# A change to a kernel

A Trainium2 kernel in raw Bass. Each change is traced through the code before it is run; then its result is given, and at the end why.

## The inputs

From the reference program:

~~~python
D_MODEL = 1024
BATCH = 1
SEQ = 512
DEPTH = 1
DEC_BATCH = 8
DEC_SEQ = 1
PAST_LEN = 1024
PAGE_SIZE = 128
HEAD_DIM = 64
POOL_WINDOWS = (2, 4, 8, 16)
POOL_WIDTH = D_MODEL // 4
POOL_GROUP = POOL_WIDTH // len(POOL_WINDOWS)
POOL_STATE = max(POOL_WINDOWS) - 1
NSA_WIDTH = D_MODEL // 2
NSA_HEADS = NSA_WIDTH // HEAD_DIM
NSA_KV_HEADS = 2
NSA_REP = NSA_HEADS // NSA_KV_HEADS
N_BRANCH = 3
CMP_BLOCK = 32
CMP_STRIDE = 16
CMP_HIDDEN = 2 * HEAD_DIM
SEL_BLOCK = 64
SEL_TOPK = 16
CMP_PER_SEL = SEL_BLOCK // CMP_STRIDE
WINDOW = 512
FORCE_BONUS = 1000.0
MEM_LEN = 256
MEM_WIDTH = D_MODEL - POOL_WIDTH - NSA_WIDTH
MEM_HEADS = 4
MEM_HEAD_DIM = MEM_WIDTH // MEM_HEADS
ROPE_DIM = HEAD_DIM // 4
ROPE_THETA = 500000.0
N_EXPERT_GROUPS = 4
EXPERTS_PER_GROUP = 8
TOP_K_INNER = 2
EXPERT_FF = 512
Q_BLOCK = 128
N_KV_SLOTS = 4
NSA_KV_WIDTH = N_BRANCH * 2 * NSA_KV_HEADS * HEAD_DIM
GATE_WIDTH = NSA_HEADS * N_BRANCH
EPS = 1e-6
~~~

The reference program's inputs, by name, type and shape:

~~~text
x_prompt: float32 [1, 512, 1024]
x_sample: float32 [8, 1, 1024]
cache_kv: float32 [1, 80, 128, 4, 2, 64]
cache_win: float32 [1, 8, 512, 2, 2, 64]
state_pool: float32 [1, 8, 15, 256]
cache_mem_kv: float32 [1, 8, 256, 2, 4, 64]
page_table: int32 [8, 8]
mem_prompt: float32 [1, 256, 1024]
g_attn: float32 [1, 1024]
w_in: float32 [1, 1024, 1816]
g_q: float32 [1, 64]
g_k: float32 [1, 3, 64]
pe_cmp: float32 [1, 2, 32, 64]
w_cmp1: float32 [1, 2, 2048, 128]
w_cmp2: float32 [1, 2, 128, 64]
w_pool: float32 [1, 4, 64, 64]
s_pool: float32 [1, 256]
g_mem: float32 [1, 1024]
w_mem_kv: float32 [1, 1024, 512]
g_mq: float32 [1, 64]
g_mk: float32 [1, 64]
g_mix: float32 [1, 1024]
w_out: float32 [1, 1024, 1024]
g_ffn: float32 [1, 1024]
w_router1: float32 [1, 1024, 4]
b_router1: float32 [1, 4]
w_router2: float32 [1, 1024, 4, 8]
b_router2: float32 [1, 4, 8]
w_gate: float32 [1, 4, 8, 1024, 512]
w_up: float32 [1, 4, 8, 1024, 512]
w_down: float32 [1, 4, 8, 512, 1024]
~~~

## The kernel

This version passes the check below. Parts that the changes do not touch are left out, as marked.

~~~python
from contextlib import ExitStack
import concourse.bass as bass
from concourse import mybir
F32 = mybir.dt.float32
BF16 = mybir.dt.bfloat16
I32 = mybir.dt.int32
U32 = mybir.dt.uint32
ALU = mybir.AluOpType
ACT = mybir.ActivationFunctionType
AX = mybir.AxisListType
P = 128
D = 1024
KD = D // P
# ... lines 14 to 18 left out
R, G = 4, 2
H = R * G
MEM = 256
MH = 4
# ... lines 23 to 41 left out
NEXP = 32
FF = 512
KF = FF // P
CAP = 64
NTOK = T + NB
NOVER = (2 * NTOK) // (CAP + 1)
NTILE = NEXP + NOVER
QMAX = (NTOK - 1) // CAP
UNIT = KD * FF
HALF = UNIT // 2
RING = 11
PARTS = 4 * KD * CAP + 2 * FF + D
# ... lines 54 to 61 left out
C_RG = C_ONE + P
C_S8 = C_RG + 64
C_BLK = C_S8 + NB
C_G4 = C_BLK + 14
C_E8 = C_G4 + 4
C_EI = C_E8 + 8
C_TOK = C_EI + 64
C_CAP = C_TOK + TILES + 1
# ... lines 70 to 76 stand in the diff
KEEP = [2 * (TILES + 1) * NEXP, NEXP, 2 * (TILES + 1), 2 * (TILES + 1), NEXP]
C_BAND = 0
C_PST = C_BAND + 12 * P
C_PDG = C_PST + 4 * NB
BW = C_PDG + 4 * NB
def constants():
    import numpy as np
    c = np.zeros((P, CW), np.float32)
    i = np.arange(P)
    c[:, C_ID:C_ID + P] = np.eye(P)
    c[:, C_CAUS:C_CAUS + P] = np.where(i[None, :] <= i[:, None], 0.0, NEG)
    for t in range(TILES):
        ok = (np.arange(32)[None, :] * 16 + 31 <= (t * P + i)[:, None]) & (np.arange(32) < NC_P)[None, :]
        c[:, C_CADD + 32 * t:C_CADD + 32 * t + 32] = np.where(ok, 0.0, NEG)
        c[:, C_CMUL + 32 * t:C_CMUL + 32 * t + 32] = ok
    inv = np.power(np.float32(500000.0), -np.arange(8, dtype=np.float32) * np.float32(2.0) / np.float32(16))
    for t in range(5):
        pos = (t * P + i if t < TILES else np.full(P, PAST)).astype(np.float32)
        ang = pos[:, None] * inv[None, :]
        c[:, C_COS + 8 * t:C_COS + 8 * t + 8] = np.cos(ang)
        c[:, C_SIN + 8 * t:C_SIN + 8 * t + 8] = np.sin(ang)
    bands = np.zeros((P, BW), np.float32)
    for w, win in enumerate(WINDOWS):
        tin, tout = i[:, None], i[None, :]
        eye = (tin == tout).astype(np.float32)
        own = ((tin <= tout) & (tout - tin < win)) / np.float32(win) - eye
        before = ((tout + P - tin < win) & (tout + P - tin > 0)) / np.float32(win)
        first = ((tin <= tout) & (tout - tin < win)) / np.minimum(tout + 1, win).astype(np.float32) - eye
# ... lines 105 to 113 left out
    c[:, C_ONE:C_ONE + P] = 1.0
    j = np.arange(64)
    c[:64, C_RG:C_RG + 64] = (j[:, None] // 8 == j[None, :] // 8) & (j[:, None] % 2 == j[None, :] % 2)
    c[:64, C_S8:C_S8 + NB] = j[:, None] // 8 == np.arange(NB)[None, :]
    c[:, C_BLK:C_BLK + 14] = np.arange(1, 15)
    c[:, C_G4:C_G4 + 4] = [4, 3, 2, 1]
    c[:, C_E8:C_E8 + 8] = np.arange(8, 0, -1)
    c[:, C_EI:C_EI + 64] = np.arange(64)
# ... lines 122 to 127 stand in the diff
            for b in range(4):
                c[32 * b + h, C_SEL + NB * (8 * u + h) + 4 * u + b] = 1.0
    return c, bands
class Chain:
    def __init__(self, eng, sem):
        self.eng, self.sem, self.n = eng, sem, 0
    def then(self, ins):
        self.n += 1
        ins.then_inc(self.sem, 1)
        self.eng.wait_ge(self.sem, self.n)
class Kernel:
# ... lines 139 to 142 left out
    def sb(self, name, shape, dt=F32, stack=None):
        return (stack or self.stack).enter_context(self.nc.sbuf_tensor(name, shape, dt))
    def sem(self, name, stack):
        self.n_sems += 1
        s = self.nc.alloc_semaphore(f"{name}_{self.n_sems}")
# ... lines 148 to 150 left out
    def close(self, stage):
        stage.close()
        self.nc.clear_and_free_semaphores(self.stage_sems)
        self.nc.all_engine_barrier()
        self.stage_sems = []
    def c(self, at, n, rows=P):
        return self.consts[0:rows, at:at + n]
# ... lines 158 to 163 left out
    def project(self):
        nc, I, O = self.nc, self.ins, self.outs
        st = ExitStack()
# ... lines 167 to 181 left out
        S = lambda n: self.sem(n, st)
# ... lines 183 to 254 left out
        def gpsimd(pool):
            pool.wait_ge(win_in, 64)
            src = I["cache_win"].rearrange("(b n) c -> b (n c)", b=NB)
            dst = O["win_s"].rearrange("(b n) c -> b (n c)", b=NB)
            w = (T - 1) * 256
            pool.dma_start(dst[:, 0:w].rearrange("b (a n) -> b a n", a=7), src[:, 256:256 + w].rearrange("b (a n) -> b a n", a=7)).then_inc(self.moved, 16)
            src = I["state_pool"].rearrange("(b n) c -> b (n c)", b=NB)
            dst = O["pool_s"].rearrange("(b n) c -> b (n c)", b=NB)
            pool.dma_start(dst[:, 0:(STATE - 1) * 256], src[:, 256:STATE * 256]).then_inc(self.moved, 16)
        def vector(dve):
# ... lines 265 to 279 left out
            def heads(t):
# ... lines 281 to 292 left out
                ch.then(nc.vector.tensor_tensor(b3, b3, gstat[0:r, t, 0:n].unsqueeze(2).broadcast_to([r, n, HD]), ALU.mult))
# ... lines 294 to 300 left out
                cos = self.c(C_COS + 8 * (t - first), 8, r).unsqueeze(1).broadcast_to([r, 14, 8])
                sin = self.c(C_SIN + 8 * (t - first), 8, r).unsqueeze(1).broadcast_to([r, 14, 8])
# ... lines 303 to 316 left out
        def scalar(act):
            def root(t):
                act.wait_ge(ms_ready, t + 1)
                nc.scalar.activation(stat[0:rows[t], t, 2:3], stat[0:rows[t], t, 1:2], ACT.Sqrt).then_inc(rms_ready, 1)
            def roots(t):
                n = groups(t)[1]
                act.wait_ge(gms_ready, t + 1)
                nc.scalar.activation(gstat[0:rows[t], t, 0:n], gstat[0:rows[t], t, 0:n], ACT.Sqrt).then_inc(grms_ready, 1)
            def take_x(t):
                act.wait_ge(xT_in_psum, t + 1)
                if t >= 2:
                    act.wait_ge(z_in_psum, done(t - 1))
                nc.scalar.copy(xT[:, t % 2, :, 0:rows[t]], pt[:, :, 0:rows[t]]).then_inc(xT_ready, 1)
            root(0)
            root(1)
            take_x(0)
            for t in range(n_items):
                r = rows[t]
                if t + 1 < n_items:
                    take_x(t + 1)
                if t + 2 < n_items:
                    root(t + 2)
                for a in range(chunks[t]):
                    act.wait_ge(z_in_psum, done(t) + a + 1)
                    dst = memz[:, t, :] if t < first else z[0:r, t - first, a * ZC:(a + 1) * ZC]
                    nc.scalar.copy(dst, in_psum(t, a)).then_inc(z_ready, 1)
                act.wait_ge(z_ready, done(t + 1))
                at, n = groups(t)
                if t >= 2:
                    act.wait_ge(z_done, t - 1)
                nc.scalar.activation(junk[0:r, t % 2, 0:n * HD], zt(t)[0:r, at:at + n * HD], ACT.Square).then_inc(sq_ready, 1)
                roots(t)
        def tensor(pe):
            def turn(t):
                r = rows[t]
                pe.wait_ge(xn_ready, t + 1)
                if t >= 1:
                    pe.wait_ge(xT_ready, t)
                for k in range(KD):
                    ins = nc.tensor.transpose(pt[:, k, 0:r], xn[0:r, t % 2, k:D:KD], self.c(C_ID, r, r))
                ins.then_inc(xT_in_psum, 1)
            def bank_free(t, a):
                if t == first and a < 2:
                    pe.wait_ge(z_ready, a + 1)
                if t > first:
                    pe.wait_ge(z_ready, done(t - 1) + a + 1)
            def product(t, a, k):
                r = rows[t]
                rhs = w_in[k][:, a * ZC:(a + 1) * ZC] if t >= first else w_mem[:, k, :]
                ins = nc.tensor.matmul(in_psum(t, a), xT[:, t % 2, k, 0:r], rhs, start=(k == 0), stop=(k == KD - 1))
                if k == KD - 1:
                    ins.then_inc(z_in_psum, 1)
            pe.wait_ge(consts_in, 16)
            turn(0)
            for t in range(n_items):
                if t + 1 < n_items:
                    turn(t + 1)
                pe.wait_ge(xT_ready, t + 1)
                if t == 0:
                    pe.wait_ge(wmem_in, 16)
                if t == first or t == sample:
                    for a in range(4):
                        bank_free(t, a)
                    for k in range(KD):
                        if t == first and k % 2 == 0:
                            pe.wait_ge(win_in, 16 * (k // 2 + 1))
                        for a in range(4):
                            product(t, a, k)
                else:
                    for a in range(chunks[t]):
                        bank_free(t, a)
                        for k in range(KD):
                            product(t, a, k)
        st.close()
# ... lines 391 to 406 left out
    def stream(self):
        nc, I, O = self.nc, self.ins, self.outs
        st = ExitStack()
        S = lambda n: self.sem(n, st)
# ... lines 411 to 413 left out
        xk, KsT, KwT, KmT, gxk, _, xv, gxv, _, Q, Qm, w2, w2pad, imp, scb, sst, kTn, gat, g64, hbias, zb, _, winK, memK = self.front_parts(
# ... lines 415 to 439 left out
        ps, z = self.ps, self.z
# ... lines 441 to 452 left out
        def half_free(eng, i):
            eng.wait_ge(sorted_, i + 1)
            eng.wait_ge(vs_ready, sum(s < NB for s, _ in HALVES[:i + 1]))
# ... lines 456 to 468 left out
        def vector(dve):
# ... lines 470 to 508 left out
            for g in range(G):
# ... lines 510 to 512 left out
                for hp in range(2):
                    h = 2 * hp + g
                    ins = nc.vector.tensor_copy(Qm[half, hp, :].rearrange("p (b x) -> p b x", x=36)[:, :, h:h + 1],
                                                cmp_[half, 32 + 8 * hp:40 + 8 * hp].unsqueeze(2))
# ... lines 517 to 571 left out
            ch.then(nc.vector.scalar_tensor_tensor(imp[:, 1, 1:15], imp[:, 0, 1:15], sst[:, 0, 0:1], self.c(C_BLK, 14, 64), ALU.is_equal, ALU.mult))
            ch.then(nc.vector.tensor_reduce(sst[:, 0, 1:2], imp[:, 1, 1:15], AX.X, ALU.max))
            ch.then(nc.vector.tensor_scalar(imp[:, 2, 1:15], self.c(C_BLK, 14, 64), sst[:, 0, 1:2], NEG, ALU.is_equal, ALU.mult))
            for par in range(2):
                out4 = ssb[:, 0:1024].rearrange("p (c t k j) -> p c t k j", c=4, t=2, k=4)
                in4 = sel0[0:64, :, :].rearrange("p a (c t k j) -> p (a c) t k j", c=2, t=2, k=4)
                mask = imp[:, 2, :].rearrange("p (c k) -> p c k", c=4).unsqueeze(3).broadcast_to([64, 4, 4, 32])
# ... lines 579 to 599 left out
        def sync(sp):
            sp.wait_ge(self.turned_x, N_ITEMS)
            sp.dma_start(w2[:, :, :], I["w_cmp2"].rearrange("q p n -> p q n")).then_inc(w_in_, 16)
            for i in range(4, len(HALVES)):
                half_free(sp, i - 4)
                if HALVES[i][0] == NB:
                    sp.wait_ge(self.stored, 16 * (2 + 4 * TILES + 5 + 1))
                self.load_half(sp, i)
            srcw = I["cache_win"].rearrange("(b p j) c -> b p j c", b=NB, j=4)
            srcm = I["cache_mem"].rearrange("(b p j) c -> b p j c", b=NB, j=2)
            for b in range(NB):
                sp.dma_start(Vw[:, b, :, :], srcw[b, :, :, 128:256]).then_inc(v_in, 16)
            for u in range(2):
                half_free(sp, len(HALVES) - 2 + u)
                for b in range(4):
                    sp.dma_start(Vm[u][:, b, :, :], srcm[4 * u + b, :, :, 256:512]).then_inc(v_in, 16)
# ... lines 616 to 875 left out
        st.close()
        return sync, gpsimd, vector, scalar, tensor
    def project_and_stream(self, st):
        project, stream = self.project(), self.stream()
        block = st.enter_context(self.nc.Block("project_and_stream"))
        @block.vector
        def _(dve):
            project[2](dve)
            stream[2](dve)
        @block.sync
        def _(sp):
            project[0](sp)
            stream[0](sp)
        @block.gpsimd
        def _(pool):
            project[1](pool)
            stream[1](pool)
        @block.scalar
        def _(act):
            project[3](act)
            stream[3](act)
        @block.tensor
        def _(pe):
            project[4](pe)
            stream[4](pe)
        self.close(st)
# ... lines 902 to 922 left out
    def kept(self):
        keep, NT = self.spare[:, HALF:], TILES + 1
        one, total, rank, pw, row = (keep[:, sum(KEEP[:j]):sum(KEEP[:j + 1])] for j in range(5))
        return one.rearrange("p (t k e) -> p t k e", t=NT, k=2), total, rank, pw.rearrange("p (t k) -> p t k", t=NT), row
    def load_mix(self, sp):
        I = self.ins
# ... lines 929 to 939 left out
    def attend(self):
        nc, I, O = self.nc, self.ins, self.outs
        st = ExitStack()
        S = lambda n: self.sem(n, st)
        ps, z = self.ps, self.z
# ... lines 945 to 994 left out
        before_u = {u: last_of[(t - (1 if kind in ("sel", "win") else 2), kind)] for u, (t, kind, _) in enumerate(units) if t >= (1 if kind in ("sel", "win") else 2)}
# ... lines 996 to 1011 left out
        def sync(sp):
            sp.dma_start(self.bands, I["bands"]).then_inc(self.bands_in, 16)
            for j in range(2):
                sp.dma_start(mz[:, j, :], O["mem_p"][j * P:(j + 1) * P, :]).then_inc(mz_in, 16)
            self.load_mix(sp)
        def gpsimd(pool):
            def square(a):
                pool.wait_ge(ssq_in_psum, a + 1)
                if a == 0:
                    pool.wait_ge(os_out, 1)
                    pool.wait_ge(ys_out, 1)
                    nc.gpsimd.tensor_tensor(sqT[:, :, 0:NB], mT[:, :, T:NTOK], mT[:, :, T:NTOK], ALU.mult).then_inc(squared, 1)
                else:
                    t = a - 1
                    pool.wait_ge(o_out, t + 1)
                    m = mT[:, 2:KD, t * P:t * P + P]
                    nc.gpsimd.tensor_tensor(sqT[:, 2:KD, :], m, m, ALU.mult).then_inc(squared, 1)
            for v in range(NV):
                if v == 5:
                    square(0)
                for t in after_end(2, v):
                    square(t + 1)
            square(TILES)
        def tensor(pe):
            for n, (srcs, _) in enumerate(pre):
# ... lines 1037 to 1195 left out
        def vector(dve):
# ... lines 1197 to 1208 left out
            def peak(u):
# ... lines 1210 to 1216 left out
                if kind == "cmp":
                    mask = self.c(C_CADD + 32 * t, NC_P).unsqueeze(1).broadcast_to([P, R, NC_P])
# ... lines 1219 to 1221 left out
                elif kind != "mem":
                    d = sc[:, :, :, t * P:(t + 1) * P]
                    ch.then(nc.vector.tensor_tensor(d, d, self.c(C_CAUS, P).unsqueeze(1).unsqueeze(1).broadcast_to([P, 2, n, P]), ALU.subtract))
# ... lines 1225 to 1228 left out
                else:
# ... lines 1230 to 1233 left out
                    for j in range(2):
                        ins = nc.vector.tensor_tensor(pr[:, j, :, :], sc[:, j, :, :], top[:, 4 * j:4 * j + 4].unsqueeze(2).broadcast_to([P, 4, NC_P]), ALU.subtract)
                    ins.then_inc(peaks, 1)
            def factor(u):
# ... lines 1238 to 1241 left out
                if kind == "cmp":
                    pr = prob(u)
                    mask = self.c(C_CMUL + 32 * t, NC_P).unsqueeze(1).broadcast_to([P, R, NC_P])
# ... lines 1245 to 1260 left out
                else:
                    nc.vector.tensor_tensor(pr, pr, f[:, n:2 * n].unsqueeze(2).broadcast_to([P, n, w]), ALU.mult).then_inc(weighed_d, 1)
# ... lines 1263 to 1405 left out
        return st, (sync, gpsimd, vector, scalar, tensor)
    def mix(self):
        nc, I, O = self.nc, self.ins, self.outs
        st = ExitStack()
        S = lambda n: self.sem(n, st)
        ps = self.ps
        NT = TILES + 1
# ... lines 1413 to 1419 left out
        room, at = self.front[:, 4 * D + KD * NTOK:], 0
# ... lines 1421 to 1425 left out
        slot_hot = slot_hot.rearrange("p (n s) -> p n s", s=CAP)
        one, total, rank, pw, row = self.kept()
# ... lines 1428 to 1430 left out
        names = ("mix_dve", "cleared", "h_in_psum", "hms", "hroot", "hn_ready", "hT_in_psum", "hT_ready", "l_in_psum",
                 "l_out", "lclear", "lexp", "hg_ready", "pair_ready", "cnt_in_psum", "tot_in_psum", "h_read", "h_copied", "hot_ready", "hot_w_ready", "table_in_psum", "w_table_in_psum", "table_ready")
        (steps, cleared, h_in_psum, hms, hroot, hn_ready, hT_in_psum, hT_ready, l_in_psum,
         l_out, lclear, lexp, hg_ready, pair_ready, cnt_in_psum, tot_in_psum, h_read, h_copied, hot_ready, hot_w_ready, table_in_psum, w_table_in_psum, table_ready) = (S(n) for n in names)
        gf, br = rows_g[:, 0:D], rows_g[:, D + 256:]
        many = prod[0:1, :, :, :].rearrange("p t k e -> p (t k e)")[:, 0:NEXP * QMAX]
        def sync(sp):
            sp.wait_ge(valued, NV)
            for i in range(2, NT):
                t = OUT_ORDER[i]
                sp.dma_start(xin[i][0:ROWS[t], :], I["x"][t * P:t * P + ROWS[t], :]).then_inc(x_in[i], 16)
            between = [(6, 7), (0, 1), (2,), (10,), (3,)]
            for i, t in enumerate(OUT_ORDER):
                r = ROWS[t]
                if i == 2:
                    sp.wait_ge(normed, TILES + 1)
                if i == 3:
                    sp.wait_ge(stored[1], 32)
                if i == NT - 1:
                    sp.wait_ge(h_in_psum, hcount[i])
                for u in between[i]:
                    self.load_unit(sp, u)
                sp.wait_ge(hn_ready, i + 1)
                sp.dma_start(self.hn_dram[t * P:t * P + r, :], hn[0:r, i % 2, :]).then_inc(stored[i % 2], 16)
                sp.dma_start(O["y"][t * P:t * P + r, :], h[i][0:r, :]).then_inc(stored[i % 2], 16)
            for u in (4, 9):
                self.load_unit(sp, u)
            sp.wait_ge(stored[0], 32 * ((NT + 1) // 2))
            sp.wait_ge(stored[1], 32 * (NT // 2))
            sp.wait_ge(l_in_psum, NT)
            self.load_unit(sp, 8)
            sp.wait_ge(l_out, NT)
            self.load_unit(sp, 5)
        def gpsimd(pool):
            pool.wait_ge(valued, NV)
            nc.gpsimd.memset(both[:, :, :], 0.0).then_inc(cleared, 1)
            nc.gpsimd.memset(lg[:, :, :], 0.0).then_inc(cleared, 1)
            pool.wait_ge(table_ready, 1)
            pool.wait_ge(stored[0], 32 * ((NT + 1) // 2))
            pool.wait_ge(stored[1], 32 * (NT // 2))
            pool.wait_ge(l_in_psum, NT)
            for p in range(2):
                self.gather(pool, p)
        def tensor(pe, last_ssq):
# ... lines 1475 to 1514 left out
            def stay_awake(n):
                for _ in range(n):
# ... lines 1517 to 1543 left out
            pe.wait_ge(hot_ready, 1)
            for hot, bank, done in ((hot_tok, 0, table_in_psum), (hot_w, 1, w_table_in_psum)):
                if bank == 1:
                    pe.wait_ge(hot_w_ready, 1)
                for t in range(NT):
                    for k in range(2):
                        r, n = ROWS[t], 2 * t + k
                        for a in range(2):
                            ins = nc.tensor.matmul(ps[CAP * a:CAP * a + CAP, bank, 0:NEXP], slot_hot[0:r, n, :], hot[0:r, t, k, :],
# ... lines 1553 to 1555 left out
        def scalar(act):
            def route(i):
                r = ROWS[OUT_ORDER[i]]
                act.wait_ge(hT_in_psum, i + 1)
                if i >= 2:
                    act.wait_ge(l_in_psum, i - 1)
                nc.scalar.copy(hT[:, i % 2, :, 0:r], ps[:, 4:6, :].rearrange("p a (k t) -> p (a k) t", t=P)[:, :, 0:r]).then_inc(hT_ready, 1)
            for i, t in enumerate(OUT_ORDER):
                r = ROWS[t]
                if t == TILES:
                    act.wait_ge(h_in_psum, hcount[i])
                    for a in range(4):
                        ins = nc.scalar.copy(spread[0:r, 256 * a:256 * a + 256], ps[32 * a:32 * a + r, 2 * (i % 2), 0:256])
                    ins.then_inc(h_copied, 1)
                if i >= 1:
                    route(i - 1)
                act.wait_ge(hms, i + 1)
                nc.scalar.activation(sq[0:r, 1:2], sq[0:r, 0:1], ACT.Sqrt).then_inc(hroot, 1)
            route(NT - 1)
            act.wait_ge(lclear, 1)
            nc.scalar.activation(ro[:, :, 0:5], ro[:, :, 0:5], ACT.Exp).then_inc(lexp, 1)
        def vector(dve, late_scales):
# ... lines 1578 to 1580 left out
            def first_top(dst, src, order, n, tmp):
                wide = lambda a: a.broadcast_to([P, NT, n])
                ranks = wide(self.c(order, n).unsqueeze(1))
                ch.then(nc.vector.tensor_reduce(tmp[:, :, 0:1], src, AX.X, ALU.max))
                ch.then(nc.vector.tensor_tensor(dst, src, wide(tmp[:, :, 0:1]), ALU.is_equal))
                ch.then(nc.vector.tensor_tensor(dst, dst, ranks, ALU.mult))
                ch.then(nc.vector.tensor_reduce(tmp[:, :, 1:2], dst, AX.X, ALU.max))
                ch.then(nc.vector.tensor_tensor(dst, ranks, wide(tmp[:, :, 1:2]), ALU.is_equal))
# ... lines 1589 to 1647 left out
            ch.then(nc.vector.tensor_tensor(f(0, 4), L[:, :, 0:4], f(48, 1).broadcast_to([P, NT, 4]), ALU.subtract))
            ch.then(nc.vector.tensor_tensor(low, L[:, :, 4:36].rearrange("p t (g e) -> p t g e", g=4),
                                            f(8, 4).unsqueeze(3).broadcast_to([P, NT, 4, 8]), ALU.mult))
# ... lines 1651 to 1655 left out
            for k in range(2):
                ins = nc.vector.tensor_tensor(one[:, :, k, :].rearrange("p t (g e) -> p t g e", g=4), f(8, 4).unsqueeze(3).broadcast_to([P, NT, 4, 8]),
                                              f(24 + 8 * k, 8).unsqueeze(2).broadcast_to([P, NT, 4, 8]), ALU.mult)
            ch.then(ins)
            nc.vector.tensor_tensor(both[:, 0:TILES, :], one[:, 0:TILES, 0, :], one[:, 0:TILES, 1, :], ALU.add)
            nc.vector.tensor_tensor(both[0:NB, TILES, :], one[0:NB, TILES, 0, :], one[0:NB, TILES, 1, :], ALU.add).then_inc(pair_ready, 1)
            each = lambda a: a.broadcast_to([P, NT, 2, NEXP])
            one3, prod3 = (a.rearrange("p t k e -> p (t k) e") for a in (one, prod))
            for k in range(2):
                nc.vector.scalar_tensor_tensor(hot_tok[:, :, k, :], self.c(C_TOK, NT).unsqueeze(2).broadcast_to([P, NT, NEXP]), -float(FAR), one[:, :, k, :], ALU.add, ALU.mult)
            dve.wait_ge(cnt_in_psum, 1)
# ... lines 1667 to 1673 stand in the diff
            ch.then(nc.vector.tensor_tensor(f(54, 1), f(54, 1), f(55, 1), ALU.mult))
            ch.then(nc.vector.reciprocal(pw[:, :, 0:1], f(54, 1)))
            ch.then(nc.vector.tensor_tensor(pw[:, :, 1:2], pw[:, :, 0:1], f(4, 1), ALU.mult))
            nc.vector.tensor_tensor(hot_w, one, each(pw.unsqueeze(3)), ALU.mult).then_inc(hot_w_ready, 1)
            dve.wait_ge(table_in_psum, 1)
            ch.then(nc.vector.tensor_scalar(row, ps[:, 0, 0:NEXP], float(FAR), self.c(C_LAST, 1), ALU.add, ALU.min))
            for a in range(2):
                half = slice(CAP * a, CAP * a + CAP)
                ins = nc.vector.tensor_copy(self.pairs[half, :], row[half, a:NEXP:2])
            ins.then_inc(table_ready, 1)
            nc.vector.tensor_scalar(self.halves[:, 0:NEXP], row, 2.0, self.c(C_HALF, 1), ALU.mult, ALU.add)
            dve.wait_ge(tot_in_psum, 1)
            ch.then(nc.vector.tensor_copy(total, ps[:, 6, 64:64 + NEXP]))
            ch.then(nc.vector.tensor_tensor(many.rearrange("p (e q) -> p e q", q=QMAX), total[0:1, :].unsqueeze(2).broadcast_to([1, NEXP, QMAX]),
                                            self.c(C_CAP, QMAX, 1).unsqueeze(1).broadcast_to([1, NEXP, QMAX]), ALU.is_gt))
            ch.then(nc.vector.tensor_reduce(f(60, 1)[0:1, 0, :], many, AX.X, ALU.add))
            nc.vector.tensor_copy(self.n_over[:, :], f(60, 1)[0:1, 0, :])
# ... lines 1691 to 1721 stand in the diff
        return self.units[u % RING][h].rearrange("p (j d) -> p j d", d=D)
    def load_unit(self, sp, u, parts=(0, 1)):
        n, m = u // 3, u % 3
        if m < 2:
            src = self.ins[("w_gate", "w_up")[m]].rearrange("(e p k) f -> e p k f", p=P, k=KD)[n]
            for j in parts:
                sp.dma_start(self.gate_or_up(u, j), src[:, 4 * j:4 * j + 4, :]).then_inc(self.unit_in[j][u % RING], 16)
        else:
# ... lines 1730 to 1736 left out
    def experts(self):
        nc, I, O = self.nc, self.ins, self.outs
        st = ExitStack()
        S = lambda n: self.sem(n, st)
        ps, xg, xg_in, unit_in = self.ps, self.xg, self.xg_in, self.unit_in
        FH = FF // 2
        _, _, xT, gc, hh, yb = self.front_parts((UNIT, UNIT, 4 * KD * CAP, 2 * FH, 2 * FH, D))
        hT = self.c(C_CAUS, KF * CAP)
# ... lines 1745 to 1759 left out
        NT = TILES + 1
        o_sizes = [2 * NT * NEXP, 2 * NT * CAP, 4 * NT * NOVER, NEXP * QMAX, 3 * NEXP, 60, NOVER, NOVER * NEXP]
        o_prod, o_slot_hot, o_tile_hot, o_many, o_scan, o_place, o_row, o_last = (self.w_b[:, sum(o_sizes[:j]):sum(o_sizes[:j + 1])] for j in range(8))
        o_slot_hot = o_slot_hot.rearrange("p (n s) -> p n s", s=CAP)
        o_tile_hot = o_tile_hot.rearrange("p (n m s) -> p n m s", m=2, s=NOVER)
        o_x = xT[:, 0, 0:4, :].rearrange("p k s -> p (k s)").rearrange("p (k s) -> p k s", s=CAP)
        def needed(eng):
            return eng.If(eng.value_load(self.n_over[0:1, 0:1], min_val=0, max_val=NOVER) > 0)
        def scatter(pool, n, slot, sem):
# ... lines 1769 to 1777 stand in the diff
                n, m = (u - RING) // 3, (u - RING) % 3
                sp.wait_ge(first_half, place[u - RING] + 1)
                self.load_unit(sp, u, (0,))
                sp.wait_ge((gate_done, up_done, y_in_psum)[m], 2 * n + 2)
                self.load_unit(sp, u, (1,))
            with needed(sp):
                sp.wait_ge(y_in_psum, 2 * NEXP)
                vg, vu = (I[w].rearrange("(e p k) f -> e p k f", p=P, k=KD) for w in ("w_gate", "w_up"))
                vd = I["w_down"].rearrange("(e h p j) d -> e p h j d", h=2, p=P, j=KF // 2)
                with sp.Fori(0, NOVER) as j:
                    sp.wait_ge(tile_free, j + 1)
                    e = sp.value_load(self.over_e[0:1, bass.ds(j, 1)], min_val=0, max_val=NEXP - 1)
# ... lines 1790 to 1797 stand in the diff
                if n % 2 == 0 and n // 2 + 3 < NEXP // 2:
                    pool.wait_ge(x_turned, n + 4)
                    self.gather(pool, n // 2 + 3)
                pool.wait_ge(y_copied, n + 1)
                if n >= 1:
                    pool.wait_ge(y_out, 16 * n)
                scatter(pool, n, n % 2, y_out)
            pool.wait_ge(self.moved, 32)
            pool.wait_ge(y_out, 16 * NEXP)
            with needed(pool):
                pool.wait_ge(x_turned, NEXP)
                pool.wait_ge(y_copied, NEXP)
                pool.wait_ge(o_tables_ready, 1)
                pool.sem_inc(tile_free, 1)
                for j in range(NOVER):
                    n = NEXP + j
                    pool.indirect_dma_start(out=xg[0:CAP, 0, :], out_offset=None, in_=self.hn_dram,
                                            in_offset=bass.IndirectOffsetOnAxis(ap=self.over_rows[:, j:j + 1].bitcast(U32), axis=0),
                                            bounds_check=NTOK - 1, oob_is_err=False).then_inc(o_xg_in, 16)
                    pool.wait_ge(o_y_ready, j + 1)
# ... lines 1818 to 1825 stand in the diff
                for k in range(chunks):
                    dst, src = ps[:, out, m * k:m * k + m], rows[:, k:w:chunks]
                    if k == 0:
                        ins = nc.tensor.matmul(dst, src, ident, start=True, stop=True)
                    else:
                        ins = nc.tensor.transpose(dst, src, ident)
                return ins
            def arrived(u, half):
                pe.wait_ge(unit_in[half][u % RING], 16 * (u // RING + 1))
            def gate_up(n):
                pe.wait_ge(xT_ready, n // 2 * 2 + 2)
                slot = n % 2
                for m, bank, done in ((0, slot, gate_done), (1, 2 + slot, up_done)):
                    w = [self.gate_or_up(3 * n + m, j) for j in range(2)]
                    for k in range(KD):
                        if k % 4 == 0:
                            arrived(3 * n + m, k // 4)
                        for h in range(2):
                            ins = nc.tensor.matmul(ps[h * CAP:h * CAP + CAP, bank, 0:FH], xT[:, n // 2 % 2, k, CAP * slot:CAP * slot + CAP], w[k // 4][:, k % 4, h * FH:h * FH + FH],
# ... lines 1845 to 1857 left out
            def down(n):
# ... lines 1859 to 1862 left out
                for k in range(KF):
# ... lines 1864 to 1866 left out
                    for a in range(2):
                        ins = nc.tensor.matmul(ps[a * CAP:a * CAP + CAP, 6 + n % 2, :], hT[:, j, h * CAP:h * CAP + CAP], wd[h][:, j, 512 * a:512 * a + 512],
# ... lines 1869 to 1886 left out
            with needed(pe):
                pe.wait_ge(y_copied, NEXP)
                pe.wait_ge(o_hot_ready, 1)
                for n in range(2 * NT):
                    r = ROWS[n // 2]
                    for a in range(2):
                        ins = nc.tensor.matmul(ps[CAP * a:CAP * a + CAP, 0, 0:2 * NOVER], o_slot_hot[0:r, n, :], o_tile_hot[0:r, n, :, :].rearrange("p m s -> p (m s)"),
                                               start=(n == 0), stop=(n == 2 * NT - 1))
                ins.then_inc(o_table_in_psum, 1)
                with pe.Fori(0, NOVER) as j:
                    pe.wait_ge(o_xg_in, j * 16 + 16)
                    turn(4, xg[0:CAP, 0, :], KD).then_inc(o_x_turned, 1)
                    pe.wait_ge(o_xT, j + 1)
                    pe.wait_ge(o_w_in, j * 48 + 48)
                    for u in range(2):
                        for k in range(KD):
                            for h in range(2):
                                ins = nc.tensor.matmul(ps[h * CAP:h * CAP + CAP, 2 * u, 0:FH], o_x[:, k, :], self.gate_or_up(u, k // 4)[:, k % 4, h * FH:h * FH + FH],
                                                       start=(k == 0), stop=(k == KD - 1))
                    ins.then_inc(o_gate_up, 1)
                    pe.wait_ge(o_hh, j + 1)
                    turn(5, hh[:, 0, :], KF // 2).then_inc(o_h_turned, 1)
                    pe.wait_ge(o_hT, j + 1)
                    for k in range(KF):
                        h, i = k // (KF // 2), k % (KF // 2)
                        for a in range(2):
# ... lines 1913 to 1920 stand in the diff
                nc.vector.tensor_copy(xT[:, p % 2, 4 * half:4 * half + 4, :].rearrange("p k s -> p (k s)"), ps[:, 4, :]).then_inc(xT_ready, 1)
            def act_fn(n):
                slot = n % 2
                g, u = ps[0:2 * CAP, slot, 0:FH], ps[0:2 * CAP, 2 + slot, 0:FH]
                dve.wait_ge(ge_ready, n + 1)
                ch.then(nc.vector.scalar_tensor_tensor(gc[:, slot, :], gc[:, slot, :], 1.0, g, ALU.add, ALU.mult))
                dve.wait_ge(up_done, n * 2 + 2)
                nc.vector.tensor_tensor(hh[:, slot, :], gc[:, slot, :], u, ALU.mult).then_inc(hh_ready, 1)
            def take_h(n):
                dve.wait_ge(h_turned, n + 1)
                nc.vector.tensor_copy(hT[:, :, :].rearrange("p k s -> p (k s)"), ps[:, 5, 0:KF * CAP]).then_inc(hT_ready, 1)
# ... lines 1932 to 1938 left out
            with needed(dve):
                dve.wait_ge(y_in_psum, 2 * NEXP)
                one, total, rank, pw, _ = self.kept()
# ... lines 1942 to 1944 left out
                experts, steps_of = self.c(C_EI, NEXP), self.c(C_CAP, QMAX)
                over, a, b = (o_scan[:, NEXP * j:NEXP * j + NEXP] for j in range(3))
                many = o_many.rearrange("p (e q) -> p e q", q=QMAX)
                ch.then(nc.vector.tensor_tensor(many, total.unsqueeze(2).broadcast_to([P, NEXP, QMAX]),
                                                steps_of.unsqueeze(1).broadcast_to([P, NEXP, QMAX]), ALU.is_gt))
# ... lines 1950 to 1958 left out
                ch.then(nc.vector.tensor_tensor(last, a[0:1, :].unsqueeze(1).broadcast_to([1, NOVER, NEXP]),
                                                self.c(C_EI, NOVER, 1).unsqueeze(2).broadcast_to([1, NOVER, NEXP]), ALU.is_le))
                ch.then(nc.vector.tensor_reduce(o_row[0:1, :], last, AX.X, ALU.add))
                ch.then(nc.vector.tensor_scalar(self.over_e[:, :], o_row[0:1, :], float(NEXP - 1), None, ALU.min))
                ch.then(nc.vector.tensor_tensor(b, a, over, ALU.subtract))
                ch.then(nc.vector.tensor_tensor(prod3, one3, b.unsqueeze(1).broadcast_to([P, 2 * NT, NEXP]), ALU.mult))
                ch.then(nc.vector.tensor_reduce(base, prod3, AX.X, ALU.add))
                many = o_many[:, 0:2 * NT * QMAX].rearrange("p (n q) -> p n q", q=QMAX)
                ch.then(nc.vector.tensor_tensor(many, rank.unsqueeze(2).broadcast_to([P, 2 * NT, QMAX]),
                                                steps_of.unsqueeze(1).broadcast_to([P, 2 * NT, QMAX]), ALU.is_ge))
                ch.then(nc.vector.tensor_reduce(full, many, AX.X, ALU.add))
                ch.then(nc.vector.scalar_tensor_tensor(slot, full, -float(CAP), rank, ALU.mult, ALU.add))
# ... lines 1971 to 1977 stand in the diff
                ch.then(nc.vector.tensor_tensor(weighted, hot, pw.rearrange("p t k -> p (t k)").unsqueeze(2).broadcast_to([P, 2 * NT, NOVER]), ALU.mult))
                for k in range(2):
                    ins = nc.vector.scalar_tensor_tensor(hot[:, k:2 * NT:2, :], self.c(C_TOK, NT).unsqueeze(2).broadcast_to([P, NT, NOVER]), -float(FAR), hot[:, k:2 * NT:2, :], ALU.add, ALU.mult)
                ins.then_inc(o_hot_ready, 1)
                dve.wait_ge(o_table_in_psum, 1)
                ch.then(nc.vector.tensor_scalar(o_row, ps[:, 0, 0:NOVER], float(FAR), self.c(C_LAST, 1), ALU.add, ALU.min))
                nc.vector.tensor_copy(self.over_rows[:, :], o_row[0:CAP, :])
                nc.vector.tensor_scalar(self.halves[:, NEXP:NTILE], o_row, 2.0, self.c(C_HALF, 1), ALU.mult, ALU.add)
                nc.vector.tensor_scalar(self.slot_w[:, NEXP:NTILE], ps[:, 0, NOVER:2 * NOVER], 0.5, None, ALU.mult).then_inc(o_tables_ready, 1)
                with dve.Fori(0, NOVER) as j:
                    g, u, v = ps[:, 0, 0:FH], ps[:, 2, 0:FH], gc[:, 0, :]
                    dve.wait_ge(o_x_turned, j + 1)
                    nc.vector.tensor_copy(o_x.rearrange("p k s -> p (k s)"), ps[:, 4, 0:KD * CAP]).then_inc(o_xT, 1)
                    dve.wait_ge(o_gate_up, j + 1)
                    dve.wait_ge(o_ge, j + 1)
                    nc.vector.scalar_tensor_tensor(v, v, 1.0, g, ALU.add, ALU.mult).then_inc(o_a1, 1)
                    dve.wait_ge(o_a1, j + 1)
# ... lines 1995 to 2002 stand in the diff
                    act.wait_ge(hh_ready, n - 1)
                nc.scalar.activation(gc[:, n % 2, :], ps[0:2 * CAP, n % 2, 0:FH], ACT.Tanh, scale=0.5).then_inc(ge_ready, 1)
            def take_y(n):
                act.wait_ge(y_in_psum, n * 2 + 2)
                if n >= 2:
                    act.wait_ge(y_out, 16 * (n - 1))
                nc.scalar.activation(yb[:, n % 2, :], ps[0:2 * CAP, 6 + n % 2, :], ACT.Copy, scale=self.slot_w[:, n:n + 1]).then_inc(y_copied, 1)
            tanh(0)
            for n in range(1, NEXP):
                tanh(n)
                take_y(n - 1)
            take_y(NEXP - 1)
            with needed(act):
                act.wait_ge(y_out, 16 * NEXP)
                with act.Fori(0, NOVER) as j:
                    act.wait_ge(o_gate_up, j + 1)
# ... lines 2019 to 2025 stand in the diff
        with self.stack:
            self.moved = self.sem("moved", self.stack)
            self.pages = sb("pages", [1, NB * NB], I32)
            self.pe_pos = sb("pe_pos", [P, 2, 16])
            self.w_a = sb("w_a", [P, 3 * KD * FF])
            self.w_b = sb("w_b", [P, 3 * KD * FF])
            self.raw = self.w_a[:, 0:8192].rearrange("p (s a b c) -> p s a b c", s=4, a=2, b=2)
            self.w1 = self.w_a[:, 8192:12288].rearrange("p (q l n) -> p q l n", q=2, l=16)
            self.kv_in = [self.sem(f"kv_in{j}", self.stack) for j in range(4)]
            self.unit_in = [[self.sem(f"unit_in{j}_{h}", self.stack) for j in range(RING)] for h in range(2)]
            self.xg_in = [self.sem(f"xg_in{j}", self.stack) for j in range(2)]
            self.pages_in, self.w1_in = self.sem("pages_in", self.stack), self.sem("w1_in", self.stack)
            self.ps = self.stack.enter_context(nc.psum_tensor("ps", [P, 8, 512], F32))
# ... lines 2039 to 2042 left out
            self.consts = sb("consts", [P, CW])
            self.pairs = sb("pairs", [P, NEXP // 2], I32)
            self.over_rows = sb("over_rows", [CAP, NOVER], I32)
            self.halves = sb("halves", [P, NTILE], I32)
            self.slot_w = sb("slot_w", [P, NTILE])
            self.xg = sb("xg", [P, 2, D])
            self.over_e = sb("over_e", [1, NOVER], I32)
            self.n_over = sb("n_over", [1, 1], I32)
# ... lines 2051 to 2053 left out
            self.kcv = self.spare[:, 0:NSEQ * 192]
            self.kcT = self.kcv[:, 0:NSEQ * 64].rearrange("p (s n) -> p s n", s=NSEQ)
            self.vc = self.kcv[0:64, NSEQ * 64:].rearrange("p (s n) -> p s n", s=NSEQ)
            room = sb("room", [P, FRONT + (TILES + 1) * ZW])
            self.front = room[:, 0:FRONT]
            self.z = room[:, FRONT:].rearrange("p (t c) -> p t c", c=ZW)
            halves = lambda a: [a[:, 0:HALF], a[:, HALF:UNIT]]
            late = 2 * UNIT + PARTS
            self.units = [halves(w[:, UNIT * j:UNIT * j + UNIT]) for w in (self.w_a, self.w_b) for j in range(3)]
# ... lines 2063 to 2070 stand in the diff
    from concourse.bass_utils import run_bass_kernel_spmd
    f = {k: np.asarray(v) for k, v in inputs.items()}
    heads = [g * R + r for r in range(R) for g in range(G)]
    col = lambda base, unit, order: [base + o * unit + j for o in order for j in range(unit)]
    kv = 768
    order = (list(range(256)) + col(256, HD, heads)
             + [kv + ((br * 2 + 0) * G + g) * HD + j for br in range(3) for g in range(G) for j in range(HD)]
             + list(range(1560, 1816))
             + [kv + ((br * 2 + 1) * G + g) * HD + j for br in range(3) for g in range(G) for j in range(HD)]
             + [1536 + h * 3 + br for br in range(3) for h in heads])
    mixed = list(range(256)) + col(256, HD, heads) + list(range(768, 1024))
    arrays = {
        "consts": constants()[0], "bands": constants()[1],
        "x": np.concatenate([f["x_prompt"][0], f["x_sample"][:, 0]], 0),
# ... lines 2085 to 2087 left out
        "g_rows": np.concatenate([f["g_attn"], f["g_mem"]], 0),
        "g_head": np.concatenate([np.tile(f["g_q"][0], H), np.repeat(f["g_k"][0][:, None], G, 1).reshape(-1),
                                  np.tile(f["g_mq"][0], MH), np.tile(f["g_mk"][0], MH)]),
# ... lines 2091 to 2094 left out
        "page_table": f["page_table"].reshape(1, -1).astype(np.int32),
        "pe": np.ascontiguousarray(f["pe_cmp"][0].reshape(2, 16, 128).transpose(2, 0, 1)),
# ... lines 2097 to 2099 left out
        "mix_rows": np.concatenate([f["g_mix"][0][mixed], f["g_ffn"][0], f["s_pool"][0], f["b_router1"][0], f["b_router2"][0].reshape(-1)]),
        "w_router": np.concatenate([f["w_router1"][0], f["w_router2"][0].reshape(D, -1)], 1),
# ... lines 2102 to 2109 left out
    arrays = {k: np.ascontiguousarray(v) for k, v in arrays.items()}
# ... lines 2111 to 2120 left out
~~~

## The check

Each version is built for the chip and then run in the instruction-level simulator with its race detector on. The run must end, and the outputs must be finite and agree with the reference within bounds. A version can fail by a data race, a semaphore race, a deadlock, NaN or inf, wrong values, a read of memory that it has not written, or a refusal by the build. The simulator fills memory that was never written with NaN and refuses most reads of bytes that still belong to an earlier tile.

## Change 1, to the kernel above

~~~diff
--- before.py
+++ after.py
@@ -70,7 +70,8 @@
 C_SEL = C_CAP + QMAX
 C_HALF = C_SEL + 16 * NB
 C_LAST = C_HALF + 1
-CW = C_LAST + 1
+C_SLOT = C_LAST + 1
+CW = C_SLOT + CAP
 FAR = 2048
 OUT_ORDER = [0, 1, TILES, 2, 3]
 ROUTE = [(TILES + 1) * n for n in (36, 72, NEXP, 2 * NEXP, 2 * NEXP, 2 * NEXP, 2 * CAP)]
@@ -122,6 +123,8 @@
     c[:, C_CAP:C_CAP + QMAX] = CAP * np.arange(1, QMAX + 1)
     c[:, C_TOK:C_TOK + 5] = i[:, None] + P * np.arange(5)[None, :]
     c[:, C_HALF] = i >= CAP
+    rank = np.arange(CAP)
+    c[:, C_SLOT + rank % 8 * 8 + (rank // 8 + 4 * (rank % 8 // 2 % 2)) % 8] = rank
     c[:, C_LAST] = np.where(i % CAP == 0, NTOK - 1, FAR)
     for u in range(2):
         for h in range(8):
@@ -1667,7 +1670,7 @@
             ch.then(nc.vector.tensor_tensor(prod, one, each(ps[:, 7, 0:NT * NEXP].rearrange("p (t e) -> p t e", t=NT).unsqueeze(2)), ALU.mult))
             ch.then(nc.vector.tensor_reduce(rank, prod3, AX.X, ALU.add))
             nc.vector.tensor_tensor(slot_hot, rank.unsqueeze(2).broadcast_to([P, 2 * NT, CAP]),
-                                    self.c(C_EI, CAP).unsqueeze(1).broadcast_to([P, 2 * NT, CAP]), ALU.is_equal).then_inc(hot_ready, 1)
+                                    self.c(C_SLOT, CAP).unsqueeze(1).broadcast_to([P, 2 * NT, CAP]), ALU.is_equal).then_inc(hot_ready, 1)
             dve.wait_ge(lexp, 1)
             ch.then(nc.vector.tensor_reduce(f(54, 1), f(0, 4), AX.X, ALU.add))
             ch.then(nc.vector.tensor_scalar(f(55, 1), f(4, 1), 1.0, None, ALU.add))
@@ -1691,31 +1694,38 @@
             dve.wait_ge(w_table_in_psum, 1)
             nc.vector.tensor_scalar(self.slot_w[:, 0:NEXP], ps[:, 1, 0:NEXP], 0.5, None, ALU.mult)
         return st, (sync, gpsimd, vector, scalar, tensor)
-    def attend_and_mix(self):
+    def attend_to_experts(self):
         self.alloc_mix()
         st_a, attend = self.attend()
         st_m, mix = self.mix()
-        with self.nc.Block("attend_and_mix") as block:
+        st_e, experts = self.experts()
+        with self.nc.Block("attend_to_experts") as block:
             @block.sync
             def _(sp):
                 attend[0](sp)
                 mix[0](sp)
+                experts[0](sp)
             @block.gpsimd
             def _(pool):
                 attend[1](pool)
                 mix[1](pool)
+                experts[1](pool)
             @block.vector
             def _(dve):
                 mix[2](dve, attend[2](dve))
+                experts[2](dve)
             @block.scalar
             def _(act):
                 attend[3](act)
                 mix[3](act)
+                experts[3](act)
             @block.tensor
             def _(pe):
                 mix[4](pe, attend[4](pe))
+                experts[4](pe)
         st_a.close()
-        self.close(st_m)
+        st_m.close()
+        self.close(st_e)
     def gate_or_up(self, u, j):
         return self.units[u % RING][j].rearrange("p (k f) -> p k f", k=KD // 2)
     def down_half(self, u, h):
@@ -1769,9 +1779,7 @@
             pool.indirect_dma_start(out=rows, out_offset=bass.IndirectOffsetOnAxis(ap=self.halves[:, n:n + 1].bitcast(U32), axis=0),
                                     in_=yb[:, slot, :], in_offset=None, bounds_check=2 * NTOK - 1, oob_is_err=False,
                                     compute_op=ALU.add).then_inc(sem, 16)
-        block = st.enter_context(nc.Block("experts"))
-        @block.sync
-        def _(sp):
+        def sync(sp):
             again = [3 * n + m + RING for n, m in uses[:24]]
             again += [u for u in range(RING, NU) if u not in again]
             for u in again:
@@ -1790,8 +1798,7 @@
                     for u, v in enumerate((vg, vu)):
                         sp.dma_start(self.w_a[:, UNIT * u:UNIT * u + UNIT].rearrange("p (k f) -> p k f", k=KD), v[bass.ds(e, 1), :, :, :].rearrange("e p k f -> (e p) k f")).then_inc(o_w_in, 16)
                     sp.dma_start(self.w_a[:, 2 * UNIT:3 * UNIT].rearrange("p (h j d) -> p h j d", h=2, d=D), vd[bass.ds(e, 1), :, :, :, :].rearrange("e p h j d -> (e p) h j d")).then_inc(o_w_in, 16)
-        @block.gpsimd
-        def _(pool):
+        def gpsimd(pool):
             pool.wait_ge(x_turned, 2)
             self.gather(pool, 2)
             for n in range(NEXP):
@@ -1818,8 +1825,7 @@
                     scatter(pool, n, 0, o_y_out)
                     pool.wait_ge(o_y_out, 16 * (j + 1))
                     pool.sem_inc(tile_free, 1)
-        @block.tensor
-        def _(pe):
+        def tensor(pe):
             def turn(out, rows, chunks):
                 m, w = rows.shape
                 ident = self.consts[0:m, C_ID:C_ID + m]
@@ -1913,8 +1919,7 @@
                             ins = nc.tensor.matmul(ps[a * CAP:a * CAP + CAP, 6, :], hT[:, i, h * CAP:h * CAP + CAP], self.down_half(2, h)[:, i, 512 * a:512 * a + 512],
                                                    start=(k == 0), stop=(k == KF - 1))
                     ins.then_inc(o_y_psum, 1)
-        @block.vector
-        def _(dve):
+        def vector(dve):
             ch = Chain(dve, steps)
             def take_x(p, half):
                 dve.wait_ge(x_turned, 2 * p + half + 1)
@@ -1971,7 +1976,7 @@
                 ch.then(nc.vector.tensor_tensor(tile, full, base, ALU.add))
                 ch.then(nc.vector.scalar_tensor_tensor(tile, full, 1.0, tile, ALU.min, ALU.mult))
                 ch.then(nc.vector.tensor_tensor(o_slot_hot, slot.unsqueeze(2).broadcast_to([P, 2 * NT, CAP]),
-                                                self.c(C_EI, CAP).unsqueeze(1).broadcast_to([P, 2 * NT, CAP]), ALU.is_equal))
+                                                self.c(C_SLOT, CAP).unsqueeze(1).broadcast_to([P, 2 * NT, CAP]), ALU.is_equal))
                 hot, weighted = o_tile_hot[:, :, 0, :], o_tile_hot[:, :, 1, :]
                 ch.then(nc.vector.tensor_tensor(hot, tile.unsqueeze(2).broadcast_to([P, 2 * NT, NOVER]),
                                                 self.c(C_EI + 1, NOVER).unsqueeze(1).broadcast_to([P, 2 * NT, NOVER]), ALU.is_equal))
@@ -1995,8 +2000,7 @@
                     nc.vector.tensor_tensor(hh[:, 0, :], v, u, ALU.mult).then_inc(o_hh, 1)
                     dve.wait_ge(o_h_turned, j + 1)
                     nc.vector.tensor_copy(hT[:, :, :].rearrange("p k s -> p (k s)"), ps[:, 5, 0:KF * CAP]).then_inc(o_hT, 1)
-        @block.scalar
-        def _(act):
+        def scalar(act):
             def tanh(n):
                 act.wait_ge(gate_done, n * 2 + 2)
                 if n >= 2:
@@ -2019,7 +2023,7 @@
                     nc.scalar.activation(gc[:, 0, :], ps[:, 0, 0:FH], ACT.Tanh, scale=0.5).then_inc(o_ge, 1)
                     act.wait_ge(o_y_psum, j + 1)
                     nc.scalar.activation(yb[:, 0, :], ps[:, 6, :], ACT.Copy, scale=self.slot_w[:, bass.ds(j + NEXP, 1)]).then_inc(o_y_ready, 1)
-        self.close(st)
+        return st, (sync, gpsimd, vector, scalar, tensor)
     def run(self):
         nc = self.nc
         sb = self.sb
@@ -2063,8 +2067,7 @@
             self.units += [halves(room[:, at:at + UNIT]) for at in (late + HALF, late + HALF + UNIT, 0, UNIT)]
             self.units.append([self.spare[:, 0:HALF], room[:, late:late + HALF]])
             self.project_and_stream(ExitStack())
-            self.attend_and_mix()
-            self.experts()
+            self.attend_to_experts()
 def kernel(**inputs):
     import numpy as np
     import concourse.bacc as bacc
~~~

### Trace

1. The diff, hunk by hunk.
- Constants: `C_SLOT` is 64 new columns after `C_LAST`, and `CW` grows by 64. The table is filled in `constants()`.
- `mix` vector: `slot_hot` compares `rank` with `C_SLOT` instead of `C_EI`.
- `attend_and_mix` becomes `attend_to_experts`: three bodies per engine in one Block. The `self.close` between mix and experts is gone, and with it a semaphore clear and an all-engine barrier.
- `experts`: five block functions become plain functions, returned with `st`. `o_slot_hot` also compares with `C_SLOT`.
- `run`: one call replaces two.

2. Is the new table a permutation of the slots? The column is `rank%8*8 + (rank//8 + 4*(rank%8//2%2))%8`.
- Rank 0 gives 0, rank 1 gives 8, rank 2 gives 16+4=20, rank 8 gives 1, rank 34 gives 16+(4+4)%8=16, rank 63 gives 56+(7+4)%8=59.
- For each residue mod 8, the eight values of `rank//8` are rotated inside their own group of eight. The map is one to one on 0..63, and every partition gets the same row.

3. Does a user assume that slot equals rank?
- Token and weight tables both use the same `slot_hot` as left operand, so row, weight and halves move together.
- `C_LAST` clamps slots 0 and 64 to NTOK-1 and leaves the others at FAR. Rank 0 still sits at column 0, so that slot is the first filled one as before.
- The overflow path computes `slot` as rank minus 64·full, compares it with the same 64 columns, and both its tables use `o_slot_hot`. The numbering is consistent.

4. Do scattered empty slots expose unwritten `xg` rows? FAR=2048 exceeds NTOK-1=519, so the gather skips such rows and the transpose by the identity reads all of them. On average 1040 pairs over 32 experts fill about 32 of 64 slots, so rows were already skipped. Any initial fill of `xg` is in omitted lines. The printed lines show no fill limited to a prefix, so this stays a small residual risk.

5. Space: 64 fp32 columns add 256 bytes per partition.
- Known: `w_a` and `w_b` 98304, `xg` 8192, `room` at least (late 12288 + 2048 + 8192)·4 = 90112, `spare` at least (2048+404)·4 = 9808, and `consts` above 4 KiB.
- That is at least 210500 bytes against about 208 KiB. It is close, but FRONT, some constant offsets and other tensors are left out, so the total cannot be formed. Nothing printed shows an overrun.

6. PSUM bank 0: DVE reads `ps[:, 0, 0:NEXP]` into `row`, while PE in experts writes bank 0 in `gate_up(0)`. PE first waits `xT_ready` ≥ 2. DVE raises it in `take_x`, after all of mix's DVE program. The Trainium skill states that DVE is strict FIFO, so that read is behind it.

7. PSUM bank 1: `self.slot_w[:, 0:NEXP]` from `ps[:, 1, ...]` is mix's last DVE instruction and carries no increment. Expert 1's gate writes bank 1 after the same `xT_ready` ≥ 2, which comes from a later DVE copy. Bank 6 (`total`) and bank 7 (`prod`) are read earlier on DVE, and `down` follows `gate_up`, so they close by the same edge.

8. Bank 4: `turn` for pair 0 can start while DVE is still computing `halves`, `total` or `slot_w`. Those touch banks 6 and 1, not 4. ACT's last `route` copy read 4:6, and it increments `hT_ready`, which the router matmul behind `l_in_psum` needs. Pool waits `l_in_psum` ≥ 5 before the first gather, and PE's turn needs that gather. No collision there.

9. Region overlap: experts' `xT`, `gc`, `hh`, `yb` alias mix's front buffers.
- DVE writes `xT` after `x_turned`. PE reached that turn after its own `hot_tok` and `hot_w` matmuls, and matmuls complete in program order.
- DMA readers of `hn` and `h`: Pool waits `stored[0]` ≥ 32·3=96 (items 0, 2, 4, two DMAs of 16 each) and `stored[1]` ≥ 64. The gather follows, then PE, then DVE.
- Pool's memsets precede its gathers in its queue and carry `cleared`. ACT's Exp is awaited through `lexp`.
- ACT writes `gc` only after `gate_done`, which lies behind `xT_ready` and all of mix's DVE work.

10. `slot_w`, `halves`, `n_over` without the barrier: ACT's `take_y` waits `y_in_psum`, downstream of `xT_ready`. Pool's scatter waits `y_copied`. Each `needed` on the other engines comes after waits downstream of `xT_ready`. On DVE, `ch.then` in `act_fn` waits on later instructions than the `n_over` copy, so the value is complete.

11. HBM: gathers read `hn_dram`, and scatters accumulate into `O["y"]`. Both were written by the DMAs counted in `stored`, and Pool holds the full count. The Trainium skill asks for exactly that completion semaphore before a dependent DMA.

12. Could the joined queues deadlock? Mix's DVE tail waits only `tot_in_psum` and `w_table_in_psum`, raised by PE in mix. PE reaches experts with no need of experts' Pool. Pool's `gather(pool, 2)` waits `x_turned` ≥ 2, fed by the first gather, already issued. SP's reloads wait on `first_half` after finishing mix. No cycle forms.

13. Semaphores: mix's chain uses `mix_dve`, and the experts' chain builds a new `Chain(dve, steps)` whose semaphore is allocated in omitted lines. `unit_in` and `xg_in` were already carried across the old boundary, so their counts do not change. Mix has 23 named ones and `unit_in` has 22. The union with attend and experts seems to fit, though attend's and experts' lists are omitted. `self.close(st_e)` clears `self.stage_sems`, the stage semaphores of attend, mix and experts, after the Block ends.

14. `hT` in experts covers `C_CAUS` plus 256 columns. Their printed readers are attend's DVE masks, and DVE waits for them through `ch.then` before the copy that writes `hT`. `C_SLOT` lies beyond them.

15. Weighing: the riskiest new access is the gate matmul into bank 1 against the unsignalled `slot_w` read, closed by `xT_ready` from a later DVE copy. What remains is unseen space, semaphore totals and omitted aliases. The forecast is a pass.

Verdict before the run: it passes the check (chance of passing: 80 in 100).

### Result

The version failed with a data race.

~~~text
RaceCondition: Single-core race (core 0)
WRITE(room) without proper synchronization with prior op READ(room) which is DVE instruction #568, but this WRITE is only synchronized with DVE instructions through #567.
Prior Instruction I-4487 : DVE TensorCopy wait:S[mix_dve_141]>=43 out=[dt.int32@n_over_set:[[1, 1], [1, 1]]] in=[dt.float32@room_set+8496:[[22596, 1], [1, 1]]] 
Current Instruction I-4491 : DVE TensorCopy wait:S[x_turned_164]>=1 out=[dt.float32@room_set+8192:[[22596, 128], [1, 512]]] in=[dt.float32@ps_set+2048:[[4096, 128], [1, 512]]]  update:S[xTe_ready_165]++1
~~~

## Trying a fix

The message names two DVE copies. I-4487, DVE instruction #568, reads `f(60, 1)` at room offset 8496 into `self.n_over`; its printed wait, `mix_dve_141` >= 43, covers only its predecessor #567. I-4491 is the first `take_x`: it writes 512 columns of `xT` from 8192, so 8192 to 8703 include 8496. The `n_over` copy and the `slot_w` instruction behind it carry no increment, and `x_turned_164` >= 1 proves neither complete. The added `experts[2](dve)` sets this off: it follows mix without the old close and its all-engine barrier. A repair can make DVE wait for completion of mix's tail. Chaining the final `slot_w` instruction covers it and the earlier copy, and leaves no mix DVE instruction uncovered at the join.

~~~diff
--- before.py
+++ after.py
@@ -1693,5 +1693,5 @@
             nc.vector.tensor_copy(self.n_over[:, :], f(60, 1)[0:1, 0, :])
             dve.wait_ge(w_table_in_psum, 1)
-            nc.vector.tensor_scalar(self.slot_w[:, 0:NEXP], ps[:, 1, 0:NEXP], 0.5, None, ALU.mult)
+            ch.then(nc.vector.tensor_scalar(self.slot_w[:, 0:NEXP], ps[:, 1, 0:NEXP], 0.5, None, ALU.mult))
         return st, (sync, gpsimd, vector, scalar, tensor)
     def attend_to_experts(self):
~~~

The chained `slot_w` raises mix's step semaphore by one and DVE waits for it before `take_x`. In-order completion then covers #568 and every earlier mix instruction. The patch adds no semaphore or storage, and no other wait depends on that chain's final count as printed. PE already supplies `w_table_in_psum`, so no cycle appears. The remaining risk is a second alias across the removed barrier in left-out lines; the printed cross-engine edges make a pass likely. Chance of passing: 85 in 100.

The patched version passed the check.

The run confirms that one completion wait behind mix's last DVE instruction closes the reported pair, although the `n_over` copy keeps no increment of its own; the patched version was not run on a chip. The patch cures the fault and keeps the whole change. Chaining the `n_over` copy instead is the other place; no run tested it alone.

## Why change 1 failed

The deciding rule is the race detector's: a DVE write over columns that an earlier DVE instruction reads needs a completion wait that covers the read, or an explicit drain or a draining barrier between the two, and queue order is not enough. Before the change, the end of the Block and `self.close(st_m)`, with its `all_engine_barrier`, protected these lines.

For a chip, the Trainium skill gives the DVE a strict FIFO queue. It says that the next op starts after the pipe empties, but that one that is not held starts earlier, and that one intervening DVE op removed a measured stale read-after-write. Here `slot_w`'s `tensor_scalar` intervenes, so only the checker probably objects; this was not run. If so, the patch adds a real completion wait that the checker asks for, and a chip would give the same results without it.

The trace in hindsight. Step 9 failed: "Region overlap: experts' `xT`, `gc`, `hh`, `yb` alias mix's front buffers." It checked PE, DMA, Pool and ACT users, but never DVE's own last read of that region. Printed numbers located it. Mix's scratch starts at `4 * D + KD * NTOK` = 4096+4160 = 8256. If it is cut in `ROUTE` order, 5·36 = 180 columns precede the next part, and `f(60, 1)` falls on 8256+180+60 = 8496. Experts' `xT` starts at 2·4096 = 8192.

Step 10 looked at the `n_over` copy only as a producer. Its inference, that a wait on a later DVE instruction covers the copy, is not what failed: the patched version passes with exactly such a wait, on `slot_w`, and with no increment on the copy. Steps 6 and 7 use the same inference across engines, and the message does not touch them. What was missing is any such wait between the copy and the first `take_x` write. Step 15 is false in its forecast of a pass, and it named the bank 1 pair as the riskiest access instead of this one. The permutation samples of step 2, the 96 of step 9 and the 23 names of step 13 recount correctly.

To carry over. When a barrier between two stages is removed, list each engine's last instructions whose completion no wait covers before the next stage's accesses, and compare the columns they read and write with the next stage's aliased buffers, including writes by the same engine.
